# Two-layer network of gated recurrence, three attentions and gated feed-forward

A Trainium2 kernel in Tile, and a series of changes to it. Each change is traced through the code, then its result is given.

The kernel keeps activations transposed, 128 features per chunk and 512 tokens along the free dimension, and runs two layers of gated recurrence, latent attention, windowed attention, cross attention and a feed-forward block. Weights stream from DRAM in units of four 128x128 blocks through `wraw`. `_part` splits each unit into a rounded part `whi` and a remainder `wlo`, and `mm3` accumulates three products into a PSUM bank. Working tiles come from two large tags, `c8` with 8 KiB slots and `t2` with 2 KiB slots, beside constants loaded once in `layers` and `setup`. The recurrence is evaluated as masked, decay-weighted score blocks whose exponents come from forward and reversed scans that restart at group edges. All semaphores and slot waits are derived from the recorded tile accesses, while `fill` interleaves projection work into the attention loops.

## The inputs

The reference program's inputs, by name, type and shape:

~~~text
x: float32 [1, 512, 1024]
mem: float32 [1, 256, 1024]
w_in: float32 [2, 1024, 8608]
g_mix: float32 [2, 1024]
a_gq: float32 [2, 384]
a_gkv: float32 [2, 256]
a_wuq: float32 [2, 384, 768]
a_wukv: float32 [2, 256, 1024]
b_lb: float32 [2, 2, 1024]
b_gout: float32 [2, 64]
c_sink: float32 [2, 8]
rel_bias: float32 [32, 8]
w_br_a: float32 [2, 512, 1024]
w_br_b: float32 [2, 512, 1024]
w_br_c: float32 [2, 512, 1024]
w_out: float32 [2, 1024, 1024]
g_x: float32 [2, 1024]
g_mem: float32 [2, 1024]
x_wq: float32 [2, 1024, 1024]
x_wkv: float32 [2, 1024, 2048]
x_wo: float32 [2, 1024, 1024]
g_ffn: float32 [2, 1024]
f_w1: float32 [2, 1024, 2816]
f_w3: float32 [2, 1024, 2816]
f_w2: float32 [2, 2816, 1024]
g_final: float32 [1024]
~~~

## The kernel

This version passes the check below.

~~~python
import math
from contextlib import ExitStack
import numpy as np
import concourse.bass as bass
import concourse.tile as tile
from concourse import mybir
F32 = mybir.dt.float32
F32R = mybir.dt.float32r
I32 = mybir.dt.int32
AF = mybir.ActivationFunctionType
ALU = mybir.AluOpType
AX = mybir.AxisListType
P = 128
D = 1024
T = 512
M = 256
NL = 2
KC = D // P
EPS = 1e-6
TINY = 1e-30
KNEE = 2.0 ** -50
FF = 2816
UNIT = 4
NC8 = 14
NT2 = 22
SPLITS = (384, 256, 32, 1024, 1024, 1024, 512, 512, 512, 128, 128, 1024, 1024, 1024)
OFF = [int(v) for v in np.cumsum((0,) + SPLITS)]
(O_CQ, O_CKV, O_KR, O_BQ, O_FF, O_FB, O_BI, O_BG, O_QC, O_KC, O_VC, O_GA, O_GB, O_GC) = OFF[:14]
BLOCKS_PER_LAYER = 744 + 8 * 24 + 8 * 8 + 22 * 24 - 8 * 16 + 8 * 16
NBLK = NL * 1528
NUNIT = NBLK // UNIT
V_GMIX, V_GX, V_GMEM, V_GFFN, V_GQ, V_GKV, V_GOUT, V_SINK, V_N = 0, 8, 16, 24, 32, 35, 37, 38, 46
VG = NL * V_N
V_GFIN, V_LB = VG, VG + 8
VTOT = VG + 8 + 32
C_MF, C_MB, C_ID, C_SWAP, C_BONE, C_SM = 0, 512, 1024, 1152, 1280, 1408
CTOT = 1408 + 128
def _consts():
    c = np.zeros((P, CTOT), np.float32)
    inv = (10000.0 ** (-np.arange(16, dtype=np.float32) / np.float32(16))).astype(np.float32)
    ang = np.arange(T, dtype=np.float32)[:, None] * inv[None, :]
    cos = np.cos(ang).T.astype(np.float32)
    sin = np.sin(ang).T.astype(np.float32)
    cs = np.concatenate([cos, cos, -sin, sin], 0)
    one = np.ones((64, T), np.float32)
    rope = np.stack([np.concatenate([one, cs], 0), np.concatenate([cs, one], 0)])
    t = np.arange(T)
    c[:, C_MF:C_MF + T] = (t % 16 != 0)
    c[:, C_MB:C_MB + T] = (t % 16 != 15)
    c[:, C_ID:C_ID + P] = np.eye(P)
    p = np.arange(P)
    c[:, C_SWAP:C_SWAP + P] = (p[:, None] == p[None, :]) | (p[:, None] == (p[None, :] ^ 32))
    c[:, C_BONE:C_BONE + P] = ((p[:, None] // 64) == (p[None, :] // 64)) / 64.0
    j = np.arange(16)
    for i in range(4):
        n = 1 << i
        c[:, C_SM + 16 * i:C_SM + 16 * i + 16] = (j % n != 0)
        c[:, C_SM + 64 + 16 * i:C_SM + 64 + 16 * i + 16] = (j % n != n - 1)
    same = (p[:, None] // 32) == (p[None, :] // 32)
    mf = (~same) | (p[:, None] <= p[None, :])
    mb = same & (p[:, None] >= p[None, :])
    m = np.concatenate([mf, mb], 1).astype(np.int32)
    return c, m, rope
_PHASE = []
def _ph(n):
    for f in _PHASE:
        f(n)
class _K:
    def __init__(self, ctx, tc, aps):
        self.tc, self.nc = tc, tc.nc
        (self.wst, self.xT, self.memT, self.vecd, self.cstd, self.mskd, self.roped, self.biasd, self.out) = aps
        self.rec = []
        self.n = 0
        self.sb = ctx.enter_context(tc.tile_pool(name="sb", bufs=1))
        self.ps = ctx.enter_context(tc.tile_pool(name="ps", bufs=8, space=bass.MemoryType.PSUM))
        self.dr = ctx.enter_context(tc.tile_pool(name="dr", bufs=1, space=bass.MemoryType.DRAM))
        self.unit = -1
        self.pos = UNIT
        self.fetched = self.parted = 0
        self.raws = {}
        self.units = {}
        self.fillers = []
    def tl(self, tag, shape, dt=F32, bufs=1):
        self.n += 1
        return self.sb.tile(shape, dt, tag=tag, bufs=bufs, name=f"{tag}_{self.n}")
    def c8(self, shape, dt=F32):
        return self.tl("c8", shape, dt, NC8)
    def t2(self, dt=F32, shape=(P, T)):
        return self.tl("t2", list(shape), dt, NT2)
    def sm(self, n, tag="sm", bufs=12):
        return self.tl(tag, [P, n], F32, bufs)
    def bank(self, shape=(P, T)):
        self.n += 1
        return self.ps.tile(list(shape), F32, tag="ps", name=f"ps_{self.n}")
    def _fetch(self, u):
        raw = self.tl("wraw", [P, UNIT * P], F32, 5)
        self.nc.sync.dma_start(raw, self.wst[u])
        self.raws[u] = raw
        self.fetched = u + 1
    def _part(self, u):
        raw = self.raws.pop(u)
        hi = self.tl("whi", [P, UNIT * P], F32R, 5)
        lo = self.tl("wlo", [P, UNIT * P], F32R, 5)
        self.nc.scalar.activation(hi, raw, AF.Copy)
        self.nc.vector.tensor_tensor(lo, raw, hi.bitcast(F32), op=ALU.subtract)
        self.units[u] = (hi, lo)
    def _next(self, n):
        if self.pos >= UNIT:
            self.unit += 1
            self.pos = 0
            while self.fetched < min(self.unit + 5, NUNIT):
                self._fetch(self.fetched)
            while self.parted < min(self.unit + 3, NUNIT):
                self._part(self.parted)
                self.parted += 1
            self.units.pop(self.unit - 1, None)
        assert self.pos + n <= UNIT
        hi, lo = self.units[self.unit]
        a = self.pos * P
        self.pos += n
        return hi[:, a:a + n * P], lo[:, a:a + n * P]
    def blk(self, name, l, rows, cols):
        self.rec.append((name, l, rows, cols))
        return self._next(1)
    def blk4(self, name, l, rows, cols):
        assert self.pos % 4 == 0
        for i in range(4):
            self.rec.append((name, l, rows, cols[i * P:(i + 1) * P]))
        return self._next(4)
    def mm(self, o, a, b, start, stop):
        self.nc.tensor.matmul(o, a, b, start=start, stop=stop)
    def mm3(self, o, a, b, start, stop):
        self.mm(o, a[0], b[0], start, False)
        self.mm(o, a[0], b[1], False, False)
        self.mm(o, a[1], b[0], False, stop)
    def proj(self, o, name, l, rows, cols, act):
        n = len(act)
        for kc in range(n):
            w = self.blk(name, l, rows[kc * P:(kc + 1) * P], cols)
            self.mm3(o, w, act[kc], kc == 0, kc == n - 1)
    def projs(self, name, l, rows, colss, act, late=None):
        banks = [self.bank() for _ in colss]
        n = len(act)
        for kc in range(n):
            if late is not None and kc == n - 1:
                late()
            for i, (b, cols) in enumerate(zip(banks, colss)):
                w = self.blk(name if isinstance(name, str) else name[i % 2], l, rows[kc * P:(kc + 1) * P], cols)
                self.mm3(b, w, act[kc], kc == 0, kc == n - 1)
        return banks
    def split(self, hi, lo, src, scale=None):
        nc = self.nc
        if scale is None:
            nc.scalar.activation(hi, src, AF.Copy)
            nc.vector.tensor_tensor(lo, src, hi.bitcast(F32), op=ALU.subtract)
        else:
            nc.scalar.activation(hi, src, AF.Copy, scale=scale)
            nc.vector.scalar_tensor_tensor(lo, src, scale, hi.bitcast(F32), op0=ALU.mult, op1=ALU.subtract)
    def fill(self, n=1):
        for _ in range(n):
            if self.fillers:
                self.fillers.pop(0)()
    def drain(self):
        while self.fillers:
            self.fill()
    def setup(self):
        nc = self.nc
        self.cst = self.tl("cst", [P, CTOT])
        nc.sync.dma_start(self.cst, self.cstd)
        self.msk = self.tl("msk", [P, 2, P], I32)
        nc.sync.dma_start(self.msk, self.mskd.rearrange("p (a b) -> p a b", a=2))
        self.ident = self.cst[:, C_ID:C_ID + P]
        self.ones = {}
        for n in (1024, 384, 256):
            t = self.tl(f"ones{n}", [P, P])
            nc.vector.memset(t, 1.0 / n)
            self.ones[n] = t
        self.eps = self.tl("eps", [P, 1])
        nc.vector.memset(self.eps, EPS)
        b = self.vec[:, V_LB:V_LB + 32].rearrange("p (d l h) -> p d l h", d=2, l=2)
        lbt = self.tl("lbt", [P, 8, 16])
        v3 = lambda i: lbt[:, i].rearrange("p (d h) -> p d h", d=2)
        mx, e0, e1, s = v3(0), v3(1), v3(2), v3(3)
        tt = nc.vector.tensor_tensor
        tt(mx, b[:, :, 0], b[:, :, 1], op=ALU.max)
        tt(e0, b[:, :, 0], mx, op=ALU.subtract)
        tt(e1, b[:, :, 1], mx, op=ALU.subtract)
        nc.scalar.activation(lbt[:, 1:3], lbt[:, 1:3], AF.Exp)
        tt(s, e0, e1, op=ALU.add)
        nc.vector.reciprocal(lbt[:, 3], lbt[:, 3])
        tt(e0, e0, s, op=ALU.mult)
        tt(e1, e1, s, op=ALU.mult)
        tt(lbt[:, 4], lbt[:, 1], lbt[:, 1], op=ALU.subtract)
        tt(lbt[:, 5], lbt[:, 1], lbt[:, 2], op=ALU.add)
        tt(lbt[:, 5], lbt[:, 5], lbt[:, 1], op=ALU.subtract)
        nc.vector.tensor_scalar(lbt[:, 6:8], lbt[:, 4:6], -1.0, 1.0, op0=ALU.mult, op1=ALU.add)
        self.lbt = lbt
        self.zz = self.tl("zz", [P, 2, 4, P])
        nc.gpsimd.memset(self.zz, 0.0)
    def col(self, c):
        return self.vec[:, c:c + 1]
    def rsqrt(self, r, ms):
        self.nc.scalar.activation(r, ms, AF.Ln, bias=self.eps)
        self.nc.scalar.activation(r, r, AF.Exp, scale=-0.5)
    def rstd(self, acc, n, width=T):
        o = self.bank()
        for i, q in enumerate(acc):
            self.mm(o[:, :width], self.ones[n], q, i == 0, i == len(acc) - 1)
        r = self.t2()
        self.rsqrt(r[:, :width], o[:, :width])
        return r[:, :width]
    def sumsq(self, c, acc, last=False):
        nc = self.nc
        q = self.t2()[:, :c.shape[-1]]
        nc.scalar.activation(q, c, AF.Square)
        if acc is None:
            return [q]
        if last:
            return acc + [q]
        nc.vector.tensor_tensor(acc[0], acc[0], q, op=ALU.add)
        return acc
    def norm_split(self, chunks, gcol, r, dst):
        nc = self.nc
        for i, c in enumerate(chunks):
            t = self.t2()[:, :r.shape[-1]]
            nc.vector.scalar_tensor_tensor(t, c, self.col(gcol + i), r, op0=ALU.mult, op1=ALU.mult)
            self.split(dst[i][0], dst[i][1], t)
    def pairs4(self, n):
        res = []
        while len(res) < n:
            a, b = self.c8([P, 4, T], F32R), self.c8([P, 4, T], F32R)
            res += [(a[:, i], b[:, i]) for i in range(4)]
        return res[:n]
    def newx(self):
        a, b = self.c8([P, 4, T]), self.c8([P, 4, T])
        return [a[:, i] for i in range(4)] + [b[:, i] for i in range(4)]
    def vpair(self, b, r=None):
        nc = self.nc
        if r is None:
            vf = self.t2()
            nc.scalar.activation(vf, b, AF.Copy)
        else:
            vf = self.timed(b, r)
        tb = self.bank([P, 4, P])
        for j in range(4):
            nc.tensor.transpose(tb[:, j], vf[:, j * P:(j + 1) * P], self.ident)
        v = (self.t2(F32R, (P, 4, P)), self.t2(F32R, (P, 4, P)))
        self.split(v[0], v[1], tb)
        return v
    def hgrn(self, l, x, xg, acc, tail):
        nc = self.nc
        lv = V_N * l
        ar = np.arange(P)
        heads = [dict(n=i) for i in range(8)]
        off = dict(q=O_BQ, f=O_FF, b=O_FB, i=O_BI, g=O_BG)
        proj = lambda o, n: self.projs("w_in", l, np.arange(D), [off[o] + n * P + ar], h)[0]
        vs, st = {}, {}
        def take_q(hd, b):
            hd["q"] = self.t2()
            nc.scalar.activation(hd["q"], b, AF.Copy)
        def take_z(hd, zs):
            for d, z in enumerate(zs):
                s, k = self.t2(), self.t2()
                nc.scalar.activation(s, z, AF.Sigmoid)
                nc.scalar.activation(k, z, AF.Sigmoid, scale=-1.0)
                hd[d] = (s, k)
        def late():
            st["r"] = self.rstd(acc, 1024)
        def decay(hd):
            hd["qk"] = self.c8([P, 4, T])
            for d in range(2):
                self.hgrn_decay(l, hd, d)
        b0, b1, bq, bv = self.projs("w_in", l, np.arange(D), [off[o] + ar for o in "fbqi"], xg, late)
        r = st["r"]
        take_z(heads[0], [self.timed(b, r) for b in (b0, b1)])
        heads[0]["q"] = self.timed(bq, r)
        vs[0] = self.vpair(bv, r)
        decay(heads[0])
        proj0 = lambda o: self.timed(self.projs("w_in", l, np.arange(D), [off[o] + P + ar], xg)[0], r)
        take_z(heads[1], [proj0("f"), proj0("b")])
        heads[1]["q"] = proj0("q")
        h = self.normed(x, r, lv + V_GMIX)
        y = self.pairs4(4)
        decay(heads[1])
        for i in range(8):
            hd, pr = heads[i], i // 2
            a = self.hgrn_scores(hd)
            if i % 2 == 0:
                osb = self.t2()
                if pr < 3:
                    vs[pr + 1] = self.vpair(proj("i", pr + 1))
            else:
                g = proj("g", pr)
                sg = self.t2()
                nc.scalar.activation(sg, g, AF.Sigmoid)
                nc.vector.tensor_tensor(sg, g, sg, op=ALU.mult)
            if i < 6:
                take_z(heads[i + 2], [proj("f", i + 2), proj("b", i + 2)])
            elif i == 6:
                fills = tail(h)
                for f in fills[:2]:
                    f()
            else:
                for f in fills[3:5]:
                    f()
            ob = self.bank()
            vh, vl = vs[pr]
            for j in range(4):
                s = slice(j * T, (j + 1) * T)
                self.mm3(ob, (vh[:, j], vl[:, j]), (a[0][:, s], a[1][:, s]), j == 0, j == 3)
            hf = slice(64 * (i % 2), 64 * (i % 2) + 64)
            nc.scalar.activation(osb[hf], ob[hf], AF.Copy)
            if i < 6:
                take_q(heads[i + 2], proj("q", i + 2))
            else:
                for f in fills[2:3] if i == 6 else fills[5:]:
                    f()
            if i % 2 == 1:
                sq = self.t2()
                nc.scalar.activation(sq, osb, AF.Square)
                ob = self.bank()
                self.mm(ob, self.cst[:, C_BONE:C_BONE + P], sq, True, True)
                r = self.t2()
                self.rsqrt(r, ob)
                nc.vector.scalar_tensor_tensor(r, osb, self.col(lv + V_GOUT), r, op0=ALU.mult, op1=ALU.mult)
                nc.vector.tensor_tensor(r, r, sg, op=ALU.mult)
                self.split(y[pr][0], y[pr][1], r)
            if i < 6:
                decay(heads[i + 2])
        return y, h
    def hgrn_decay(self, l, hd, d):
        nc = self.nc
        tt = nc.vector.tensor_tensor
        c = d * 8 + hd["n"]
        lb, omlb = self.lbt[:, 4 + l, c:c + 1], self.lbt[:, 6 + l, c:c + 1]
        f, kk = hd[d]
        nc.scalar.activation(f, f, AF.Identity, bias=lb, scale=omlb)
        g = self.t2()
        nc.gpsimd.tensor_scalar(g, f, TINY, KNEE, op0=ALU.max, op1=ALU.min)
        nc.vector.tensor_scalar(f, f, KNEE, None, op0=ALU.max)
        nc.scalar.activation(g, g, AF.Ln, scale=1.0 / KNEE)
        nc.scalar.activation(f, f, AF.Ln)
        nc.gpsimd.tensor_tensor(f, f, g, op=ALU.add)
        cc = self.t2()
        scan = lambda o, m, x: nc.vector.tensor_tensor_scan(o, m, x, 0.0, op0=ALU.mult, op1=ALU.add)
        if d == 0:
            scan(cc, self.cst[:, C_MF:C_MF + T], f)
        else:
            scan(cc[:, ::-1], self.cst[:, C_MB:C_MB + T][:, ::-1], f[:, ::-1])
        c3 = cc.rearrange("p (j i) -> p j i", i=32)
        ref, rest = (c3[:, :, 15], c3[:, :, 31]) if d == 0 else (c3[:, :, 16], c3[:, :, 0])
        sc = self.sm(64 * 3 + 16, "smx", 3)
        t4, pf, sf, rc = sc[:, 0:64], sc[:, 64:128], sc[:, 128:192], sc[:, 192:208]
        v4 = lambda a: a.rearrange("p (v j) -> p v j", v=4)
        bc = lambda a: a.unsqueeze(1).to_broadcast([P, 4, 16])
        nc.vector.tensor_copy(rc, ref)
        tt(v4(t4), bc(rc), bc(rest), op=ALU.add)
        scan(pf, self.cst[:, C_SM:C_SM + 64], t4)
        scan(sf[:, ::-1], self.cst[:, C_SM + 64:C_SM + 128][:, ::-1], t4[:, ::-1])
        eq, ek = (pf, sf) if d == 0 else (sf, pf)
        tt(v4(eq), v4(eq), bc(rest), op=ALU.subtract)
        tt(v4(ek), v4(ek), bc(rc), op=ALU.subtract)
        nc.scalar.activation(sc[:, 64:192], sc[:, 64:192], AF.Exp)
        fh = c3[:, :, 0:16] if d == 0 else c3[:, :, 16:32]
        tt(fh, fh, rc.unsqueeze(2).to_broadcast([P, 16, 16]), op=ALU.subtract)
        nc.scalar.activation(f, cc, AF.Exp)
        nc.scalar.activation(cc, cc, AF.Exp, scale=-1.0)
        qd, ki = hd["qk"][:, 2 * d], hd["qk"][:, 2 * d + 1]
        tt(qd, hd["q"], f, op=ALU.mult)
        nc.vector.scalar_tensor_tensor(ki, kk, omlb, cc, op0=ALU.mult, op1=ALU.mult)
        lt = self.c8([P, 4, 2, 256])
        for i in range(4):
            n, nb = 1 << i, 8 >> i
            for w, (src, ex) in enumerate(((qd, eq), (ki, ek))):
                half = (1 - d) if w == 0 else d
                eng = nc.gpsimd if w == 0 else nc.vector
                sv = src.rearrange("p (b s n i) -> p b s n i", s=2, n=n, i=32)[:, :, half]
                ev = ex[:, 16 * i:16 * i + 16].rearrange("p (b s n) -> p b s n", s=2, n=n)[:, :, half]
                ov = lt[:, i, w].rearrange("p (b n i) -> p b n i", n=n, i=32)
                if n == 1:
                    sv, ev, ov = sv[:, :, 0], ev[:, :, 0], ov[:, :, 0]
                    ev = ev.unsqueeze(2).to_broadcast([P, nb, 32])
                elif nb == 1:
                    sv, ev, ov = sv[:, 0], ev[:, 0], ov[:, 0]
                    ev = ev.unsqueeze(2).to_broadcast([P, n, 32])
                else:
                    ev = ev.unsqueeze(3).to_broadcast([P, nb, n, 32])
                eng.tensor_tensor(ov, sv, ev, op=ALU.mult)
        hd["lt", d] = lt
    def hgrn_scores(self, hd):
        nc = self.nc
        tt = nc.vector.tensor_tensor
        one = lambda o, a, b: self.mm(o, a, b, True, True)
        qk, lf, lr = hd["qk"], hd["lt", 0], hd["lt", 1]
        bd, bb = self.bank([P, 4, P]), self.bank([P, 4, P])
        for j in range(4):
            js = slice(j * P, (j + 1) * P)
            one(bd[:, j], qk[:, 1, js], qk[:, 0, js])
            one(bb[:, j], qk[:, 3, js], qk[:, 2, js])
        for j in range(4):
            one(bd[0:64, j, 64:128], lf[:, 1, 1, 64 * j:64 * j + 64], lf[:, 1, 0, 64 * j:64 * j + 64])
            one(bd[64:128, j, 0:64], lr[:, 1, 1, 64 * j:64 * j + 64], lr[:, 1, 0, 64 * j:64 * j + 64])
            for i in range(2):
                a, b = 64 * i, 64 * i + 32
                ps = slice(64 * j + 32 * i, 64 * j + 32 * i + 32)
                one(bd[a:a + 32, j, b:b + 32], lf[:, 0, 1, ps], lf[:, 0, 0, ps])
                one(bd[b:b + 32, j, a:a + 32], lr[:, 0, 1, ps], lr[:, 0, 0, ps])
        ah, al = self.c8([P, 4 * T], F32R), self.c8([P, 4 * T], F32R)
        z = self.zz
        for i, b in enumerate((bd, bb)):
            nc.vector.copy_predicated(z[:, i], self.msk[:, i].unsqueeze(1).to_broadcast([P, 4, P]), b)
        zd = self.t2(shape=(P, 4, P))
        tt(zd, z[:, 0], z[:, 1], op=ALU.add)
        dg = lambda a: bass.AP(a.tensor, a.offset, [list(a.ap[0]), [640, 4], [1, P]])
        dh, dl = dg(ah), dg(al)
        nc.scalar.activation(dh, zd, AF.Copy)
        tt(dl, zd, dh.bitcast(F32), op=ALU.subtract)
        h0, h1 = slice(0, P), slice(P, 2 * P)
        for i in range(3):
            g = self.bank()
            if i == 0:
                one(g[:, 0:128], lf[:, 2, 1, h0], lf[:, 2, 0, h0])
                one(g[:, 128:384], lf[:, 3, 1, h0], lf[:, 3, 0])
                one(g[:, 384:512], lr[:, 2, 1, h0], lr[:, 2, 0, h0])
            elif i == 1:
                one(g[:, 0:256], lf[:, 3, 1, h1], lf[:, 3, 0])
                one(g[:, 256:512], lr[:, 3, 1, h0], lr[:, 3, 0])
            else:
                one(g[:, 0:128], lf[:, 2, 1, h1], lf[:, 2, 0, h1])
                one(g[:, 128:384], lr[:, 3, 1, h1], lr[:, 3, 0])
                one(g[:, 384:512], lr[:, 2, 1, h1], lr[:, 2, 0, h1])
            s = slice(i * 640 + 128, (i + 1) * 640)
            self.split(ah[:, s], al[:, s], g)
        return ah, al
    def branch(self, l, gate, wname, rows, y, h, merged, first):
        nc = self.nc
        allr = np.arange(D)
        st = {}
        def gates(c):
            def run():
                st[c] = self.projs("w_in", l, allr, [gate + c * P + np.arange(P)], h)[0]
                if c % 2 == 1:
                    for i in (c - 1, c):
                        sg = self.t2()
                        nc.scalar.activation(sg, st[i], AF.Sigmoid)
                        st[i] = sg
            return run
        def out(c0):
            def run():
                for c in (c0, c0 + 1):
                    sg = st.pop(c)
                    pb = self.projs(wname, l, rows, [c * P + np.arange(P)], y)[0]
                    if first:
                        nc.vector.tensor_tensor(merged[c], pb, sg, op=ALU.mult)
                    else:
                        nc.vector.tensor_tensor(sg, pb, sg, op=ALU.mult)
                        nc.vector.tensor_tensor(merged[c], merged[c], sg, op=ALU.add)
            return run
        res = []
        for c in range(0, KC, 2):
            res += [gates(c), gates(c + 1), out(c)]
        return res
    def mla_pre(self, l, h):
        nc = self.nc
        st = {"ckv": [], "cq": [], "acc": {}}
        def latent(nm, off, c, n):
            def run():
                if nm == "ckv" and c == 0:
                    st["rope"] = [self.t2(), self.t2()]
                    for e in range(2):
                        nc.sync.dma_start(st["rope"][e], self.roped[e])
                b, = self.projs("w_in", l, np.arange(D), [off + c * P + np.arange(P)], h)
                t = self.t2()
                nc.scalar.activation(t, b, AF.Copy)
                st["acc"][nm] = self.sumsq(t, st["acc"].get(nm), c == n - 1)
                st[nm].append(t)
            return run
        def key():
            kr = O_KR + np.arange(32)
            krs = O_KR + np.concatenate([np.arange(16, 32), np.arange(16)])
            b, = self.projs("w_in", l, np.arange(D), [np.concatenate([kr, krs, kr, krs])], h)
            u = st["u"] = self.t2()
            for e, a in ((0, slice(64, 128)), (1, slice(0, 64))):
                nc.vector.tensor_tensor(u[a], b[a], st["rope"][e][a], op=ALU.mult)
        self.mst = st
        return [latent("ckv", O_CKV, 0, 2), latent("ckv", O_CKV, 1, 2), key] + \
            [latent("cq", O_CQ, c, 3) for c in range(3)]
    def mla(self, l):
        nc = self.nc
        lv = V_N * l
        r256, r384 = np.arange(256), np.arange(384)
        scale = 96 ** -0.5
        raw, rope, u = self.mst, self.mst["rope"], self.mst["u"]
        ckv = [(self.t2(F32R), self.t2(F32R)) for _ in range(2)]
        cq = [(self.t2(F32R), self.t2(F32R)) for _ in range(3)]
        self.fill()
        rkv, rq = self.rstd(raw["acc"]["ckv"], 256), self.rstd(raw["acc"]["cq"], 384)
        krr = self.bank()
        self.mm(krr, self.cst[:, C_SWAP:C_SWAP + P], u, True, True)
        self.norm_split(raw["ckv"], lv + V_GKV, rkv, ckv)
        ktab = self.c8([P, 4, T], F32R)
        kt = [(ktab[:, 0], ktab[:, 1]), (ktab[:, 2], ktab[:, 3])]
        for e in range(2):
            a = slice(64, 128) if e == 0 else slice(0, 64)
            self.split(kt[e][0][a], kt[e][1][a], krr[a])
        self.norm_split(raw["cq"], lv + V_GQ, rq, cq)
        self.fill()
        y = self.pairs4(4)
        def keys(pr):
            ncols = np.concatenate([(2 * pr + s) * 128 + np.arange(64) for s in range(2)])
            kb, vb = self.projs("a_wukv", l, r256, [ncols, ncols + 64], ckv)
            for e in range(2):
                a = slice(0, 64) if e == 0 else slice(64, 128)
                self.split(kt[e][0][a], kt[e][1][a], kb[a])
            return self.vpair(vb)
        def query(hd):
            nope = hd * 96 + np.arange(64)
            rp = hd * 96 + 64 + np.arange(32)
            rps = hd * 96 + 64 + np.concatenate([np.arange(16, 32), np.arange(16)])
            cols = np.concatenate([nope, rp, rps] if hd % 2 == 0 else [rp, rps, nope])
            qb = self.projs("a_wuq", l, r384, [cols], cq)[0]
            qf = self.t2()
            nc.vector.scalar_tensor_tensor(qf, qb, scale, rope[hd % 2], op0=ALU.mult, op1=ALU.mult)
            qt = (self.t2(F32R), self.t2(F32R))
            self.split(qt[0], qt[1], qf)
            return qt
        v = keys(0)
        qt = query(0)
        self.fill()
        for hd in range(8):
            pr, e = hd // 2, hd % 2
            ps = []
            for j in range(4):
                js = slice(j * P, (j + 1) * P)
                s = self.bank()
                self.mm3(s, (qt[0][:, js], qt[1][:, js]), kt[e], True, True)
                st = self.sm(4)
                nm, sm, rs = st[:, 0:1], st[:, 1:2], st[:, 2:3]
                nc.vector.reduce_max(nm, s, axis=AX.X, negate=True)
                p = self.t2()
                nc.scalar.activation(p, s, AF.Exp, bias=nm, accum_out=sm)
                nc.vector.reciprocal(rs, sm)
                nc.vector.tensor_scalar(p, p, rs, None, op0=ALU.mult)
                ps.append(p)
            self.fill(2 - hd % 2)
            pta, ptb = self.c8([P, 4, T], F32R), self.c8([P, 4, T], F32R)
            for j in range(4):
                js = slice(j * P, (j + 1) * P)
                tb = self.bank([P, 4, P])
                for k in range(4):
                    nc.tensor.transpose(tb[:, k], ps[j][:, k * P:(k + 1) * P], self.ident)
                self.split(pta[:, :, js], ptb[:, :, js], tb)
            vn = v
            if hd < 7:
                if e == 1:
                    vn = keys(pr + 1)
                qt = query(hd + 1)
            o = self.bank()
            for k in range(4):
                self.mm3(o, (v[0][:, k], v[1][:, k]), (pta[:, k], ptb[:, k]), k == 0, k == 3)
            a = slice(64 * e, 64 * e + 64)
            self.split(y[pr][0][a], y[pr][1][a], o[a])
            v = vn
        return y
    def window_pre(self, l, h):
        st = self.wst_ = {}
        def step(nm, cols):
            def run():
                b, = self.projs("w_in", l, np.arange(D), [cols], h)
                if nm == "k":
                    kv = st["kv"] = self.c8([P, 4, T], F32R)
                    self.split(kv[:, 0], kv[:, 1], b)
                elif nm == "q":
                    st["q"] = (self.t2(F32R), self.t2(F32R))
                    self.split(st["q"][0], st["q"][1], b, scale=0.125)
                else:
                    kv = st["kv"]
                    vf = self.t2()
                    self.nc.scalar.activation(vf, b, AF.Copy)
                    tb = self.bank([P, 4, P])
                    for j in range(4):
                        self.nc.tensor.transpose(tb[:, j], vf[:, j * P:(j + 1) * P], self.ident)
                    st["v"] = [kv[:, 2 + i].rearrange("p (a b) -> p a b", a=4) for i in range(2)]
                    self.split(st["v"][0], st["v"][1], tb)
            return run
        return [step("k", O_KC + np.arange(P)), step("v", O_VC + np.arange(P)), step("q", self.qcol(0))]
    def qcol(self, b):
        return O_QC + np.concatenate([b * 64 + np.arange(64), (4 + b) * 64 + np.arange(64)])
    def window(self, l, h):
        nc = self.nc
        lv = V_N * l
        allr = np.arange(D)
        kv = self.wst_["kv"]
        k = (kv[:, 0], kv[:, 1])
        qt = self.wst_["q"]
        vh, vl = self.wst_["v"]
        y = self.pairs4(4)
        def query(b):
            qt = (self.t2(F32R), self.t2(F32R))
            self.split(qt[0], qt[1], b, scale=0.125)
            return qt
        spans = [(P if j == 0 else 0, 256 if j == 3 else 384) for j in range(4)]
        def scores(bq, e):
            hd = bq + 4 * e
            a = slice(64 * e, 64 * e + 64)
            bias = self.t2(shape=(P, 384))
            nc.sync.dma_start(bias, self.biasd[hd])
            s = [self.t2(shape=(P, 384)) for _ in range(4)]
            st = self.sm(16, "smw", 4)
            nm, sm, es, rs = st[:, 0:4], st[:, 4:8], st[:, 8:12], st[:, 12:16]
            for j, (lo, hi) in enumerate(spans):
                sb = self.bank()
                js = slice(j * P, (j + 1) * P)
                ks = slice((j - 1) * P + lo, (j - 1) * P + hi)
                o = sb[:, :hi - lo]
                self.mm3(o, (qt[0][a, js], qt[1][a, js]), (k[0][a, ks], k[1][a, ks]), True, True)
                nc.vector.tensor_tensor(s[j][:, lo:hi], o, bias[:, lo:hi], op=ALU.add)
                nc.vector.reduce_max(nm[:, j:j + 1], s[j][:, lo:hi], axis=AX.X)
            sink = self.col(lv + V_SINK + hd)
            nc.vector.tensor_scalar(nm, nm, sink, -1.0, op0=ALU.max, op1=ALU.mult)
            nc.scalar.activation(es, nm, AF.Exp, bias=sink)
            for j, (lo, hi) in enumerate(spans):
                nc.scalar.activation(s[j][:, lo:hi], s[j][:, lo:hi], AF.Exp, bias=nm[:, j:j + 1],
                                     accum_out=sm[:, j:j + 1])
            nc.vector.tensor_tensor(es, es, sm, op=ALU.add)
            nc.vector.reciprocal(rs, es)
            for j, (lo, hi) in enumerate(spans):
                nc.vector.tensor_scalar(s[j][:, lo:hi], s[j][:, lo:hi], rs[:, j:j + 1], None, op0=ALU.mult)
            return s
        s = scores(0, 0)
        for i in range(8):
            bq, e = i // 2, i % 2
            a = slice(64 * e, 64 * e + 64)
            if i % 2 == 0:
                self.fill(2)
            else:
                self.fill(1)
                if bq < 3:
                    qb = self.projs("w_in", l, allr, [self.qcol(bq + 1)], h)[0]
            pta, ptb = self.c8([P, 4, 384], F32R), self.c8([P, 4, 384], F32R)
            for kb in range(4):
                qs = [j for j in (kb - 1, kb, kb + 1) if 0 <= j < 4]
                tb = self.bank()
                for n, j in enumerate(qs):
                    c = (kb - j + 1) * P
                    nc.tensor.transpose(tb[:, n * P:(n + 1) * P], s[j][:, c:c + P], self.ident)
                w = len(qs) * P
                self.split(pta[:, kb, :w], ptb[:, kb, :w], tb[:, :w])
            if i < 7:
                if e == 1:
                    qt = query(qb)
                s = scores((i + 1) // 2, (i + 1) % 2)
            o = self.bank()
            for kb in (0, 3, 1, 2):
                q0 = max(kb - 1, 0) * P
                w = 256 if kb in (0, 3) else 384
                x = (pta[:, kb, :w], ptb[:, kb, :w])
                self.mm3(o[:, q0:q0 + w], (vh[:, kb], vl[:, kb]), x, kb == 0, kb == 2)
            self.split(y[bq][0][a], y[bq][1][a], o[a])
        return y
    def memnorm(self, l):
        nc = self.nc
        m = self.c8([P, KC, M])
        nc.sync.dma_start(m, self.memT)
        if l == 0:
            acc = None
            for c in range(KC):
                acc = self.sumsq(m[:, c], acc, c == KC - 1)
            r = self.rstd(acc, 1024, M)
            self.rmem = self.tl("rmem", [P, M])
            nc.vector.tensor_copy(self.rmem, r)
        ma, mb = self.c8([P, KC, M], F32R), self.c8([P, KC, M], F32R)
        mn = [(ma[:, i], mb[:, i]) for i in range(KC)]
        self.norm_split([m[:, c] for c in range(KC)], V_N * l + V_GMEM, self.rmem, mn)
        return mn
    def memkv(self, l, mn):
        allr = np.arange(D)
        ka, kb = self.c8([P, KC, M], F32R), self.c8([P, KC, M], F32R)
        for c in range(KC):
            b = self.bank()
            self.proj(b[:, :M], "x_wkv", l, allr, c * P + np.arange(P), mn)
            self.split(ka[:, c], kb[:, c], b[:, :M])
        va, vb = self.c8([P, 2, D], F32R), self.c8([P, 2, D], F32R)
        for g in range(2):
            banks = [self.bank() for _ in range(2)]
            for kc in range(KC):
                w = self.blk4("x_wkv", l, allr[kc * P:(kc + 1) * P], D + g * T + np.arange(T))
                for j in range(2):
                    js = slice(j * P, (j + 1) * P)
                    self.mm3(banks[j], (mn[kc][0][:, js], mn[kc][1][:, js]), w, kc == 0, kc == KC - 1)
            for j in range(2):
                gs = slice(g * T, (g + 1) * T)
                self.split(va[:, j, gs], vb[:, j, gs], banks[j])
        return [(ka[:, i], kb[:, i]) for i in range(KC)], (va, vb)
    def cross(self, l, xg, acc, kk, vv):
        nc = self.nc
        allr = np.arange(D)
        y = self.pairs4(8)
        va, vb = vv
        def query(banks):
            res = []
            for b in banks:
                qt = (self.t2(F32R), self.t2(F32R))
                self.split(qt[0], qt[1], self.timed(b, st["r"]), scale=1.0 / 16)
                res.append(qt)
            return res
        st = {}
        def late():
            st["r"] = self.rstd(acc, 1024)
        qcols = lambda hd: [(2 * hd + c) * P + np.arange(P) for c in range(2)]
        def scores(hd, qs):
            ps = []
            for j2 in range(2):
                s = self.bank([P, 2, M])
                for i in range(2):
                    js = slice((2 * j2 + i) * P, (2 * j2 + i + 1) * P)
                    for c in range(2):
                        self.mm3(s[:, i], (qs[c][0][:, js], qs[c][1][:, js]), kk[2 * hd + c], c == 0, c == 1)
                st = self.sm(8)
                nm, sm, rs = st[:, 0:2], st[:, 2:4], st[:, 4:6]
                nc.vector.reduce_max(nm, s, axis=AX.X, negate=True)
                p = self.t2(shape=(P, 2, M))
                for i in range(2):
                    nc.scalar.activation(p[:, i], s[:, i], AF.Exp, bias=nm[:, i:i + 1], accum_out=sm[:, i:i + 1])
                nc.vector.reciprocal(rs, sm)
                for i in range(2):
                    nc.vector.tensor_scalar(p[:, i], p[:, i], rs[:, i:i + 1], None, op0=ALU.mult)
                ps.append(p)
            return ps
        def values(hd, pt):
            for c in range(2):
                o = self.bank()
                vs = slice((2 * hd + c) * P, (2 * hd + c + 1) * P)
                for k in range(2):
                    self.mm3(o, (va[:, k, vs], vb[:, k, vs]), pt[k], k == 0, k == 1)
                self.split(y[2 * hd + c][0], y[2 * hd + c][1], o)
        first = self.projs("x_wq", l, allr, qcols(0) + qcols(1), xg, late)
        nxt = {0: first[:2], 1: first[2:]}
        qs = query(nxt.pop(0))
        for hd in range(4):
            ps = scores(hd, qs)
            if hd < 3:
                qs = query(nxt.pop(hd + 1))
                if hd < 2:
                    nxt[hd + 2] = self.projs("x_wq", l, allr, qcols(hd + 2), xg)
            pt = [(self.t2(F32R), self.t2(F32R)) for _ in range(2)]
            for j2 in range(2):
                tb = self.bank([P, 2, M])
                for k in range(2):
                    for i in range(2):
                        nc.tensor.transpose(tb[:, k, i * P:(i + 1) * P], ps[j2][:, i, k * P:(k + 1) * P], self.ident)
                ds = slice(j2 * M, (j2 + 1) * M)
                for k in range(2):
                    self.split(pt[k][0][:, ds], pt[k][1][:, ds], tb[:, k])
            if hd > 0:
                values(hd - 1, old)
            old = pt
        values(3, old)
        return y
    def scaled(self, x, gcol):
        nc = self.nc
        xg = self.pairs4(KC)
        def put(c):
            hi, lo = xg[c]
            nc.scalar.activation(hi, x[c], AF.Copy, scale=self.col(gcol + c))
            nc.vector.scalar_tensor_tensor(lo, x[c], self.col(gcol + c), hi.bitcast(F32),
                                           op0=ALU.mult, op1=ALU.subtract)
        return xg, put
    def residual(self, name, l, rows, act, x, xold, gcol=None):
        nc = self.nc
        acc = xg = None
        put = None
        if gcol is not None and gcol >= 0:
            xg, put = self.scaled(x, gcol)
        for c in range(KC):
            b, = self.projs(name, l, rows, [c * P + np.arange(P)], act)
            nc.vector.tensor_tensor(x[c], b, xold[c], op=ALU.add)
            if put is not None:
                put(c)
            if gcol is not None:
                acc = self.sumsq(x[c], acc, c == KC - 1)
        return xg, acc
    def normed(self, x, r, gcol):
        h = self.pairs4(KC)
        self.norm_split(x, gcol, r, h)
        return h
    def timed(self, b, r):
        t = self.t2()
        self.nc.vector.tensor_tensor(t, b, r, op=ALU.mult)
        return t
    def ffn(self, l, xg, acc, x, gnext):
        nc = self.nc
        allr = np.arange(D)
        st = {}
        def late():
            st["r"] = self.rstd(acc, 1024)
        for hf in range(2):
            u = self.pairs4(11)
            for i in range(11):
                cols = (11 * hf + i) * P + np.arange(P)
                if hf == 0 and i < 2:
                    if i == 0:
                        first = self.projs(("f_w1", "f_w3"), l, allr, [cols, cols, cols + P, cols + P], xg, late)
                    a, b = first[2 * i:2 * i + 2]
                else:
                    a, = self.projs("f_w1", l, allr, [cols], xg)
                    b, = self.projs("f_w3", l, allr, [cols], xg)
                a, b, s = self.timed(a, st["r"]), self.timed(b, st["r"]), self.t2()
                nc.scalar.activation(s, a, AF.Sigmoid)
                nc.vector.tensor_tensor(a, a, b, op=ALU.mult)
                nc.vector.tensor_tensor(s, a, s, op=ALU.mult)
                self.split(u[i][0], u[i][1], s)
            res = self.residual("f_w2", l, 11 * hf * P + np.arange(11 * P), u, x, x, gnext if hf == 1 else None)
        return res
    def layers(self):
        nc = self.nc
        allr = np.arange(D)
        self.vec = self.tl("vec", [P, VTOT])
        nc.sync.dma_start(self.vec, self.vecd)
        x = self.newx()
        for c in range(KC):
            nc.sync.dma_start(x[c], self.xT[:, c])
            if c < 5:
                self._fetch(c)
        self.setup()
        acc = None
        xg, put = self.scaled(x, V_GMIX)
        for c in range(KC):
            put(c)
            acc = self.sumsq(x[c], acc, c == KC - 1)
        spill = self.xT
        for l in range(NL):
            lv = V_N * l
            if l > 0:
                spill = self.dr.tile([P, KC, T], F32, name=f"xs{l}")
                for c in range(KC):
                    nc.sync.dma_start(spill[:, c], x[c])
            _ph(f'hgrn{l}')
            yb, h = self.hgrn(l, x, xg, acc, lambda h: self.mla_pre(l, h))
            _ph(f'mla{l}')
            merged = self.newx()
            self.fillers += self.branch(l, O_GB, "w_br_b", np.arange(512), yb, h, merged, True)
            self.fillers += self.window_pre(l, h)
            ya = self.mla(l)
            self.drain()
            _ph(f'win{l}')
            self.fillers += self.branch(l, O_GA, "w_br_a", np.arange(512), ya, h, merged, False)
            yc = self.window(l, h)
            self.drain()
            _ph(f'brc{l}')
            crow = np.concatenate([np.concatenate([b * 64 + np.arange(64), (4 + b) * 64 + np.arange(64)])
                                   for b in range(4)])
            for f in self.branch(l, O_GC, "w_br_c", crow, yc, h, merged, False):
                f()
            _ph(f'wout{l}')
            mg = self.pairs4(KC)
            for c in range(KC):
                self.split(mg[c][0], mg[c][1], merged[c])
            x = self.newx()
            for c in range(KC):
                nc.sync.dma_start(x[c], spill[:, c])
            mn = self.memnorm(l)
            xg, acc = self.residual("w_out", l, allr, mg, x, x, lv + V_GX)
            _ph(f'memkv{l}')
            kk, vv = self.memkv(l, mn)
            _ph(f'cross{l}')
            yx = self.cross(l, xg, acc, kk, vv)
            _ph(f'xwo{l}')
            xg, acc = self.residual("x_wo", l, allr, yx, x, x, lv + V_GFFN)
            _ph(f'ffn{l}')
            xg, acc = self.ffn(l, xg, acc, x, lv + V_N + V_GMIX if l + 1 < NL else -1)
        r = self.rstd(acc, 1024)
        for c in range(KC):
            t = self.t2()
            nc.vector.scalar_tensor_tensor(t, x[c], self.col(V_GFIN + c), r, op0=ALU.mult, op1=ALU.mult)
            nc.sync.dma_start(self.out[:, c], t)
        assert self.pos == UNIT and self.unit == NUNIT - 1, (self.unit, self.pos, len(self.rec))
def _t5_bucket(rel):
    nb, mx = 16, 8
    ret = (rel > 0).astype(np.int64) * nb
    n = np.abs(rel)
    large = mx + (np.log(np.maximum(n, 1).astype(np.float32) / np.float32(mx))
                  / np.float32(math.log(128 / mx)) * np.float32(nb - mx)).astype(np.int32)
    return ret + np.where(n < mx, n, np.minimum(large, nb - 1))
def _cols(a):
    a = np.asarray(a)
    return np.moveaxis(a.reshape(a.shape[:-1] + (-1, P)), -1, 0).reshape(P, -1)
def _layout(inp):
    f = {k: np.asarray(v) for k, v in inp.items()}
    xT = np.ascontiguousarray(f["x"][0].T.reshape(KC, P, T).transpose(1, 0, 2))
    memT = np.ascontiguousarray(f["mem"][0].T.reshape(KC, P, M).transpose(1, 0, 2))
    cols = []
    for l in range(NL):
        for n in ("g_mix", "g_x", "g_mem", "g_ffn", "a_gq", "a_gkv"):
            cols.append(_cols(f[n][l]))
        cols.append(np.tile(f["b_gout"][l], 2)[:, None])
        cols.append(np.tile(f["c_sink"][l][None], (P, 1)))
    cols.append(_cols(f["g_final"]))
    cols.append(_cols(f["b_lb"]))
    vec = np.ascontiguousarray(np.concatenate(cols, 1))
    assert vec.shape == (P, VTOT), vec.shape
    rel = np.arange(384)[None, :] - P - np.arange(P)[:, None]
    ext = np.concatenate([f["rel_bias"], np.full((1, 8), -1e30, np.float32)], 0)
    idx = np.where(np.abs(rel) <= 128, _t5_bucket(rel), 32)
    bias = np.ascontiguousarray(ext[idx].transpose(2, 0, 1))
    cst, msk, rope = _consts()
    return dict(xT=xT, memT=memT, vec=vec, cst=cst, msk=msk, rope=rope, bias=bias)
def _stream(inp, rec):
    w = np.empty((NUNIT, P, UNIT, P), np.float32)
    cache = {}
    for i, (name, l, rows, cols) in enumerate(rec):
        if name not in cache:
            cache[name] = np.asarray(inp[name])
        w[i // UNIT, :, i % UNIT] = cache[name][l][np.ix_(rows, cols)]
    return w.reshape(NUNIT, P, UNIT * P)
def build(nc, arrays):
    aps = []
    ap = lambda n, a, dt: nc.dram_tensor(n, a, dt, kind="ExternalInput").ap()
    aps.append(ap("in_w_dram", (NUNIT, P, UNIT * P), F32))
    for n in ("xT", "memT", "vec", "cst", "msk", "rope", "bias"):
        aps.append(ap(f"in_{n}_dram", arrays[n].shape, mybir.dt.from_np(arrays[n].dtype)))
    aps.append(nc.dram_tensor("out_0_dram", (P, KC, T), F32, kind="ExternalOutput").ap())
    with tile.TileContext(nc) as tc, ExitStack() as ctx:
        k = _K(ctx, tc, aps)
        k.layers()
    return k.rec
def kernel(**inputs):
    import concourse.bacc as bacc
    from concourse.bass_utils import run_bass_kernel_spmd
    nc = bacc.Bacc("TRN2", target_bir_lowering=False, num_devices=1)
    lay = _layout(inputs)
    rec = build(nc, lay)
    arrays = {f"in_{n}_dram": a for n, a in lay.items()}
    arrays["in_w_dram"] = _stream(inputs, rec)
    r = run_bass_kernel_spmd(nc, [arrays], core_ids=[0])
    y = r.results[0]["out_0_dram"]
    return np.ascontiguousarray(y.transpose(1, 0, 2).reshape(D, T).T)[None]
~~~

## The check

Each version is built for the chip and then run in the instruction-level simulator with its race detector on. The run must end, and the outputs must be finite and agree with the reference within bounds. A version can fail by a data race (a PSUM bank conflict among them), a semaphore race, a deadlock, NaN or inf, wrong values, a read of memory that it has not written, or a refusal by the build. The simulator fills memory that was never written with NaN and refuses most reads of bytes that still belong to an earlier tile. Tile gives a tile its slot at its first write; tiles of one tag take their slots in the order in which the code first writes them, while other ready work may be reordered; a deadlock over slots is found when the kernel is built.

## Change 1, to the kernel above

~~~diff
--- before.py
+++ after.py
@@ -22,7 +22,8 @@
 FF = 2816
 UNIT = 4
 NC8 = 14
-NT2 = 22
+NT2 = 25
+WB = 5
 SPLITS = (384, 256, 32, 1024, 1024, 1024, 512, 512, 512, 128, 128, 1024, 1024, 1024)
 OFF = [int(v) for v in np.cumsum((0,) + SPLITS)]
 (O_CQ, O_CKV, O_KR, O_BQ, O_FF, O_FB, O_BI, O_BG, O_QC, O_KC, O_VC, O_GA, O_GB, O_GC) = OFF[:14]
@@ -33,8 +34,8 @@
 VG = NL * V_N
 V_GFIN, V_LB = VG, VG + 8
 VTOT = VG + 8 + 32
-C_MF, C_MB, C_ID, C_SWAP, C_BONE, C_SM = 0, 512, 1024, 1152, 1280, 1408
-CTOT = 1408 + 128
+C_M, C_ID, C_SWAP, C_BONE, C_SM = 0, 512, 640, 768, 896
+CTOT = 896 + 128
 def _consts():
     c = np.zeros((P, CTOT), np.float32)
     inv = (10000.0 ** (-np.arange(16, dtype=np.float32) / np.float32(16))).astype(np.float32)
@@ -45,17 +46,16 @@
     one = np.ones((64, T), np.float32)
     rope = np.stack([np.concatenate([one, cs], 0), np.concatenate([cs, one], 0)])
     t = np.arange(T)
-    c[:, C_MF:C_MF + T] = (t % 16 != 0)
-    c[:, C_MB:C_MB + T] = (t % 16 != 15)
+    c[:, C_M:C_M + T] = (t % 16 != 0)
     c[:, C_ID:C_ID + P] = np.eye(P)
     p = np.arange(P)
     c[:, C_SWAP:C_SWAP + P] = (p[:, None] == p[None, :]) | (p[:, None] == (p[None, :] ^ 32))
-    c[:, C_BONE:C_BONE + P] = ((p[:, None] // 64) == (p[None, :] // 64)) / 64.0
+    c[:, C_BONE:C_BONE + P] = ((p[:, None] // 64) == (p[None, :] // 64))
     j = np.arange(16)
     for i in range(4):
         n = 1 << i
         c[:, C_SM + 16 * i:C_SM + 16 * i + 16] = (j % n != 0)
-        c[:, C_SM + 64 + 16 * i:C_SM + 64 + 16 * i + 16] = (j % n != n - 1)
+        c[:, C_SM + 64 + 16 * (3 - i):C_SM + 80 + 16 * (3 - i)] = (j % n != 0)
     same = (p[:, None] // 32) == (p[None, :] // 32)
     mf = (~same) | (p[:, None] <= p[None, :])
     mb = same & (p[:, None] >= p[None, :])
@@ -93,14 +93,14 @@
         self.n += 1
         return self.ps.tile(list(shape), F32, tag="ps", name=f"ps_{self.n}")
     def _fetch(self, u):
-        raw = self.tl("wraw", [P, UNIT * P], F32, 5)
+        raw = self.tl("wraw", [P, UNIT * P], F32, WB)
         self.nc.sync.dma_start(raw, self.wst[u])
         self.raws[u] = raw
         self.fetched = u + 1
     def _part(self, u):
         raw = self.raws.pop(u)
-        hi = self.tl("whi", [P, UNIT * P], F32R, 5)
-        lo = self.tl("wlo", [P, UNIT * P], F32R, 5)
+        hi = self.tl("whi", [P, UNIT * P], F32R, WB)
+        lo = self.tl("wlo", [P, UNIT * P], F32R, WB)
         self.nc.scalar.activation(hi, raw, AF.Copy)
         self.nc.vector.tensor_tensor(lo, raw, hi.bitcast(F32), op=ALU.subtract)
         self.units[u] = (hi, lo)
@@ -108,7 +108,7 @@
         if self.pos >= UNIT:
             self.unit += 1
             self.pos = 0
-            while self.fetched < min(self.unit + 5, NUNIT):
+            while self.fetched < min(self.unit + WB, NUNIT):
                 self._fetch(self.fetched)
             while self.parted < min(self.unit + 3, NUNIT):
                 self._part(self.parted)
@@ -170,11 +170,8 @@
         self.msk = self.tl("msk", [P, 2, P], I32)
         nc.sync.dma_start(self.msk, self.mskd.rearrange("p (a b) -> p a b", a=2))
         self.ident = self.cst[:, C_ID:C_ID + P]
-        self.ones = {}
-        for n in (1024, 384, 256):
-            t = self.tl(f"ones{n}", [P, P])
-            nc.vector.memset(t, 1.0 / n)
-            self.ones[n] = t
+        self.ones = self.tl("ones", [P, P])
+        nc.vector.memset(self.ones, 1.0)
         self.eps = self.tl("eps", [P, 1])
         nc.vector.memset(self.eps, EPS)
         b = self.vec[:, V_LB:V_LB + 32].rearrange("p (d l h) -> p d l h", d=2, l=2)
@@ -199,15 +196,15 @@
         nc.gpsimd.memset(self.zz, 0.0)
     def col(self, c):
         return self.vec[:, c:c + 1]
-    def rsqrt(self, r, ms):
-        self.nc.scalar.activation(r, ms, AF.Ln, bias=self.eps)
+    def rsqrt(self, r, s, n):
+        self.nc.scalar.activation(r, s, AF.Ln, bias=self.eps, scale=1.0 / n)
         self.nc.scalar.activation(r, r, AF.Exp, scale=-0.5)
     def rstd(self, acc, n, width=T):
         o = self.bank()
         for i, q in enumerate(acc):
-            self.mm(o[:, :width], self.ones[n], q, i == 0, i == len(acc) - 1)
+            self.mm(o[:, :width], self.ones, q, i == 0, i == len(acc) - 1)
         r = self.t2()
-        self.rsqrt(r[:, :width], o[:, :width])
+        self.rsqrt(r[:, :width], o[:, :width], n)
         return r[:, :width]
     def sumsq(self, c, acc, last=False):
         nc = self.nc
@@ -321,7 +318,7 @@
                 ob = self.bank()
                 self.mm(ob, self.cst[:, C_BONE:C_BONE + P], sq, True, True)
                 r = self.t2()
-                self.rsqrt(r, ob)
+                self.rsqrt(r, ob, 64)
                 nc.vector.scalar_tensor_tensor(r, osb, self.col(lv + V_GOUT), r, op0=ALU.mult, op1=ALU.mult)
                 nc.vector.tensor_tensor(r, r, sg, op=ALU.mult)
                 self.split(y[pr][0], y[pr][1], r)
@@ -343,10 +340,11 @@
         nc.gpsimd.tensor_tensor(f, f, g, op=ALU.add)
         cc = self.t2()
         scan = lambda o, m, x: nc.vector.tensor_tensor_scan(o, m, x, 0.0, op0=ALU.mult, op1=ALU.add)
+        mask = self.cst[:, C_M:C_M + T]
         if d == 0:
-            scan(cc, self.cst[:, C_MF:C_MF + T], f)
+            scan(cc, mask, f)
         else:
-            scan(cc[:, ::-1], self.cst[:, C_MB:C_MB + T][:, ::-1], f[:, ::-1])
+            scan(cc[:, ::-1], mask, f[:, ::-1])
         c3 = cc.rearrange("p (j i) -> p j i", i=32)
         ref, rest = (c3[:, :, 15], c3[:, :, 31]) if d == 0 else (c3[:, :, 16], c3[:, :, 0])
         sc = self.sm(64 * 3 + 16, "smx", 3)
@@ -356,7 +354,7 @@
         nc.vector.tensor_copy(rc, ref)
         tt(v4(t4), bc(rc), bc(rest), op=ALU.add)
         scan(pf, self.cst[:, C_SM:C_SM + 64], t4)
-        scan(sf[:, ::-1], self.cst[:, C_SM + 64:C_SM + 128][:, ::-1], t4[:, ::-1])
+        scan(sf[:, ::-1], self.cst[:, C_SM + 64:C_SM + 128], t4[:, ::-1])
         eq, ek = (pf, sf) if d == 0 else (sf, pf)
         tt(v4(eq), v4(eq), bc(rest), op=ALU.subtract)
         tt(v4(ek), v4(ek), bc(rc), op=ALU.subtract)
@@ -820,7 +818,7 @@
         x = self.newx()
         for c in range(KC):
             nc.sync.dma_start(x[c], self.xT[:, c])
-            if c < 5:
+            if c < WB:
                 self._fetch(c)
         self.setup()
         acc = None
~~~

The change keeps one forward mask, one `ones` tile and an unscaled `C_BONE`, moves the mean divisor into `rsqrt`, names the weight depth `WB`, and raises `NT2` to 25. Two things are to be checked: whether the masks at `C_M` and `C_SM + 64`, read forward, restart each reversed scan at its group edges, and whether all `sb` tiles fit a partition.

`C_M` holds `(t % 16 != 0)`, and `scan` multiplies its running state by the mask, so a zero restarts it. With `f[:, ::-1]`, step k works on column 511 - k, whose residue modulo 16 is 15 - (k mod 16). A reversed group begins at residue 15, which is k mod 16 = 0, where the mask is zero. In the reversed `t4`, steps 16(3 - i) to 16(3 - i) + 15 cover level i. The new line writes `(j % n != 0)` with n = 2^i at those steps; n divides 16, so each restart meets a group's last column.

Per partition, in KiB: `c8` 14 x 8 = 112, `t2` 25 x 2 = 50, weights 15 x 2 = 30, `zz` 4, `cst` 4, `msk` and `rmem` 2, `ones` and `lbt` 1, `smx` 2.44, and `vec`, `sm`, `smw`, `eps` about 1.19. The sum, 206.6, lies below the roughly 208 usable KiB that the Trainium skill's page "SBUF — State Buffer" gives.

`scale=1.0 / n` multiplies each sum before `self.eps` is added, so the means are unchanged apart from rounding.

Verdict: it passes the check.

Result: the version passed the check.

## Change 2, to the kernel above

~~~diff
--- before.py
+++ after.py
@@ -22,7 +22,8 @@
 FF = 2816
 UNIT = 4
 NC8 = 14
-NT2 = 22
+NT2 = 25
+WB = 5
 SPLITS = (384, 256, 32, 1024, 1024, 1024, 512, 512, 512, 128, 128, 1024, 1024, 1024)
 OFF = [int(v) for v in np.cumsum((0,) + SPLITS)]
 (O_CQ, O_CKV, O_KR, O_BQ, O_FF, O_FB, O_BI, O_BG, O_QC, O_KC, O_VC, O_GA, O_GB, O_GC) = OFF[:14]
~~~

The change raises `NT2`, the slot count of tag `t2`, from 22 to 25 and defines a constant `WB`. Two things are to be checked: whether 25 `t2` slots fit a partition of SBUF beside `c8`, the weight buffers, `cst`, the three `ones` tiles and `zz`, and whether the code's order of first writes to `t2` stays free of deadlock with 25 slots.

Every tag of pool `sb` reserves its slot count times its largest tile. In bytes per partition, `c8` takes 14 x 8192 = 114,688, and `t2` now takes 25 x 2048 = 51,200. The tags `wraw`, `whi` and `wlo` take 15 x 2048 = 30,720. `cst` has 1536 fp32 columns, 6,144 bytes; `zz` takes 4,096; the three `ones` tiles take 1,536; `msk` and `rmem` take 2,048; `lbt` takes 512. `smx` takes 3 x 832 = 2,496, and `vec`, `sm`, `smw` and `eps`, padded to 32 bytes, take 544, 384, 256 and 32.

The total is 214,656 bytes. The Trainium skill's page "SBUF — State Buffer" leaves about 208 KiB of the 224 after the descriptor scratch, which is 212,992 bytes. The pool is over by about 1.6 KiB, and the three added slots alone are 6 KiB of it.

The order of first writes to `t2` is untouched, and three more slots only loosen its waits. `WB` is read by no line. The pool cannot be placed, so the build stops before any instruction runs.

Verdict: the build refuses it.

Result: the version was refused by the build.

~~~text
ValueError: Not enough space for pool "sb" with 209.625 kb per partition, max_allocated=0 in MemoryType.SB. There was 207.8740234375 kb per partition left
  Pool allocated at kernel.py:75
  line 933, in kernel: rec = build(nc, lay)
  line 924, in build: with tile.TileContext(nc) as tc, ExitStack() as ctx:
~~~

## Change 3, on top of change 1

~~~diff
--- before.py
+++ after.py
@@ -35,7 +35,7 @@
 V_GFIN, V_LB = VG, VG + 8
 VTOT = VG + 8 + 32
 C_M, C_ID, C_SWAP, C_BONE, C_SM = 0, 512, 640, 768, 896
-CTOT = 896 + 128
+CTOT = 896 + 64
 def _consts():
     c = np.zeros((P, CTOT), np.float32)
     inv = (10000.0 ** (-np.arange(16, dtype=np.float32) / np.float32(16))).astype(np.float32)
@@ -55,7 +55,6 @@
     for i in range(4):
         n = 1 << i
         c[:, C_SM + 16 * i:C_SM + 16 * i + 16] = (j % n != 0)
-        c[:, C_SM + 64 + 16 * (3 - i):C_SM + 80 + 16 * (3 - i)] = (j % n != 0)
     same = (p[:, None] // 32) == (p[None, :] // 32)
     mf = (~same) | (p[:, None] <= p[None, :])
     mb = same & (p[:, None] >= p[None, :])
@@ -354,7 +353,7 @@
         nc.vector.tensor_copy(rc, ref)
         tt(v4(t4), bc(rc), bc(rest), op=ALU.add)
         scan(pf, self.cst[:, C_SM:C_SM + 64], t4)
-        scan(sf[:, ::-1], self.cst[:, C_SM + 64:C_SM + 128], t4[:, ::-1])
+        scan(sf[:, ::-1], self.cst[:, C_SM:C_SM + 64], t4[:, ::-1])
         eq, ek = (pf, sf) if d == 0 else (sf, pf)
         tt(v4(eq), v4(eq), bc(rest), op=ALU.subtract)
         tt(v4(ek), v4(ek), bc(rc), op=ALU.subtract)
~~~

The change drops the second 64-column mask from `cst`, shrinks `CTOT` to match, and has the reversed `sf` scan read the mask that `pf` reads. Two things are to be checked: whether the mask at `C_SM` gives each 16-column group of the reversed `t4` its own restart period, and whether every remaining slice of `cst` lies inside the new `CTOT`.

`t4` holds four 16-column copies of the same sums, one per level i, and the suffix scan for level i must restart every n = 2^i columns. `t4[:, ::-1]` delivers level 3 first: steps 0 to 15 are level 3, steps 48 to 63 level 0. The mask slice at `C_SM` is read forward, and its block b has period 2^b. Level i therefore meets block 3 - i, and the periods for levels 3, 2, 1, 0 are 1, 2, 4, 8 where 8, 4, 2, 1 are needed. No level gets its own.

At level 3 the mask is zero at every step, so `sf` keeps a single `t4` value where up to eight belong together. At level 0 it adds up to eight where one belongs. For `d == 0` these sums become `ek`, for `d == 1` `eq`; after `AF.Exp` they scale the tiles `lt` that `hgrn_scores` multiplies.

The new `CTOT` is 960. The constants end at 512, 640, 768 and 896, and both scans read 896 to 960, so every slice lies inside. The recurrence's scores between blocks carry wrong decays, and the output is wrong.

Verdict: it gives wrong values.

Result: the version gave wrong values.

~~~text
output 0 (1, 512, 1024): relative error 5.356e-01 (under 2e-2 is asked for); farthest at (0, 320, 442): 5.034082412719727 for -7.19366979598999
~~~
